# A change to a kernel

A Trainium2 kernel in raw Bass. Each change is traced through the code before it is run; then its result is given, and at the end why.

## The inputs

From the reference program:

~~~python
D_MODEL = 1024
BATCH = 1
SEQ = 512
DEPTH = 2
DEC_BATCH = 1
DEC_SEQ = 64
PAST_LEN = 512
CHUNK = 64
N_A_LAYERS = DEPTH // 2
N_B_LAYERS = DEPTH - N_A_LAYERS
M_HEADS = 8
M_DV = D_MODEL // M_HEADS
M_DK = M_DV // 2
M_IN = 2 * M_HEADS * M_DK + 2 * D_MODEL + 2 * M_HEADS
A_HEADS = 8
A_DH = D_MODEL // (2 * A_HEADS)
N_BUCKETS = 32
MAX_DISTANCE = 128
Q_BLOCK = 128
D_FF = -(-8 * D_MODEL // (3 * 256)) * 256
EPS = 1e-6
NEG_BIG = -1e30
kernel_name = 'yoco_mlstm_diffattn_stream_step'
_drawn_inputs = setup_inputs
def setup_inputs(seed: int = 0) -> dict:
    key = jax.random.key(seed)
    ks = jax.random.split(key, 40)
    def nrm(k, shape, scale):
        return jax.random.normal(k, shape, jnp.float32) * scale
    def gain(k, shape):
        return 1.0 + nrm(k, shape, 0.02)
    fan = D_MODEL ** -0.5
    b_in = nrm(ks[12], (N_A_LAYERS, M_HEADS), 0.1)
    b_f = jnp.linspace(3.0, 6.0, M_HEADS, dtype=jnp.float32)[None, :] + nrm(ks[13], (N_A_LAYERS, M_HEADS), 0.1)
    return {
        'x_prompt': nrm(ks[0], (BATCH, SEQ, D_MODEL), 1.0),
        'x_sample': nrm(ks[1], (DEC_BATCH, DEC_SEQ, D_MODEL), 1.0),
        'c_prompt': nrm(ks[2], (BATCH, D_MODEL), 1.0),
        'c_sample': nrm(ks[3], (DEC_BATCH, D_MODEL), 1.0),
        'state_mlstm_C': nrm(ks[4], (N_A_LAYERS, DEC_BATCH, M_HEADS, M_DK, M_DV), 0.1),
        'state_mlstm_n': nrm(ks[5], (N_A_LAYERS, DEC_BATCH, M_HEADS, M_DK), 0.1),
        'state_mlstm_m': jax.random.uniform(ks[6], (N_A_LAYERS, DEC_BATCH, M_HEADS), jnp.float32, 0.0, 2.0),
        'cache_k': nrm(ks[7], (DEC_BATCH, PAST_LEN, A_HEADS, 2, A_DH), 1.0),
        'cache_v': nrm(ks[8], (DEC_BATCH, PAST_LEN, A_HEADS, 2 * A_DH), 1.0),
        'ada_w': nrm(ks[9], (DEPTH, D_MODEL, 6 * D_MODEL), 0.5 * fan),
        'ada_b': nrm(ks[10], (DEPTH, 6 * D_MODEL), 0.02),
        'norm_g': gain(ks[11], (DEPTH, 2, D_MODEL)),
        'mlstm_w_in': nrm(ks[14], (N_A_LAYERS, D_MODEL, M_IN), fan),
        'mlstm_b_gates': jnp.concatenate([b_in, b_f], axis=-1),
        'mlstm_head_g': gain(ks[15], (N_A_LAYERS, M_HEADS, M_DV)),
        'mlstm_w_out': nrm(ks[16], (N_A_LAYERS, D_MODEL, D_MODEL), fan),
        'kv_norm_g': gain(ks[17], (D_MODEL,)),
        'w_k': nrm(ks[18], (D_MODEL, D_MODEL), fan),
        'w_v': nrm(ks[19], (D_MODEL, D_MODEL), fan),
        'k_norm_g': gain(ks[20], (A_DH,)),
        'attn_w_q': nrm(ks[21], (N_B_LAYERS, D_MODEL, D_MODEL), fan),
        'q_norm_g': gain(ks[22], (N_B_LAYERS, A_DH)),
        'attn_lambda': nrm(ks[23], (N_B_LAYERS, 4, A_DH), 0.1),
        'attn_head_g': gain(ks[24], (N_B_LAYERS, 2 * A_DH)),
        'attn_w_o': nrm(ks[25], (N_B_LAYERS, D_MODEL, D_MODEL), fan),
        'rel_bias': nrm(ks[26], (N_BUCKETS, A_HEADS), 0.5),
        'ffn_w_gate': nrm(ks[27], (DEPTH, D_MODEL, D_FF), fan),
        'ffn_w_up': nrm(ks[28], (DEPTH, D_MODEL, D_FF), fan),
        'ffn_w_down': nrm(ks[29], (DEPTH, D_FF, D_MODEL), D_FF ** -0.5),
    }
def setup_inputs(seed=0):
    import zlib
    import numpy as np
    out = dict(_drawn_inputs(seed))
    spreads = {}
    factors = {'mlstm_head_g': 8.0,
     'kv_norm_g': 2.85,
     'k_norm_g': 2.943,
     'q_norm_g': 8.0,
     'attn_head_g': 99.202,
     'cache_v': 35.438}
    for name, (base, spread) in spreads.items():
        noise = np.random.default_rng([zlib.crc32(name.encode()), seed]).standard_normal(out[name].shape)
        drawn = base * np.exp(spread * noise) if base else spread * noise
        out[name] = __import__('jax').numpy.asarray(drawn.astype(out[name].dtype))
    for name, factor in factors.items():
        out[name] = (out[name] * factor).astype(out[name].dtype)
    return out
~~~

## The kernel

This version passes the check below. Parts that the changes do not touch are left out, as marked.

~~~python
import math
from contextlib import ExitStack
import numpy as np
import concourse.bass as bass
from concourse import mybir
F32 = mybir.dt.float32
F32R = mybir.dt.float32r
ALU = mybir.AluOpType
ACT = mybir.ActivationFunctionType
AX = mybir.AxisListType
P = 128
D = 1024
KT = D // P
TP, TS = 512, 64
T = TP + TS
HT = T // 2
# ... lines 17 to 23 left out
FH = FT // 2
MK = FH // 2
PAST = 512
EPS = 1e-6
# ... lines 28 to 53 left out
BUF = [0, 1, 0, 1, 0, 0, 1]
SHIFT = [0, 0, 1, 0, 1, 0, 1]
N_IN, N_FFN0, N_KV, N_FFN1 = range(4)
# ... lines 57 to 59 left out
OUT_PARTS = tuple((pair, part) for part in range(2) for pair in range(4))
# ... lines 61 to 68 left out
    def wait(self, but=0):
        self.eng.wait_ge(self.sem, self.turns + (self.n - but))
def loop(eng, count, body, steps=None, per_turn=0):
# ... lines 72 to 81 left out
        steps.n, steps.turns = start + per_turn * count, 0
def build(nc, x_in, cond, consts, small, oh_line, table, w_stream, w_down, ada_w, c0n_in, kcache, vcache,
          line_dram, y_out, cp_out, cs_out, m_out, k_out, vp_out, vs_out):
    with ExitStack() as ctx:
        sem = lambda name: ctx.enter_context(nc.semaphore(name))
        psum = ctx.enter_context(nc.psum_tensor("psum", [P, 8, 512], F32))
# ... lines 88 to 101 left out
        raw = new("raw", [P, 2, FH * P])
        w_parts = [[new(f"w_{part}{s}", [P, FH, P], F32R) for part in ("hi", "lo")] for s in range(2)]
# ... lines 104 to 111 left out
        rstd = new("rstd", [P, T])
        tmp = new("tmp", [P, 6, T])
# ... lines 114 to 123 left out
        xr = at("xr", [P, KT, T], buf_at[1])
# ... lines 125 to 127 left out
        w_q1 = [at(f"w_q1_{part}", [P, KT, P], off + n * KT * P * 4, F32R) for n, part in enumerate(("hi", "lo"))]
# ... lines 129 to 186 left out
        mean_sq = cst[:, C_MEAN:C_MEAN + 1].broadcast_to([P, P])
        LAMC, VEC = tiny[:, 0:1], tiny[:, 1:2]
        halves = lambda bank, lo=0, n=HT: psum[:, bank:bank + 2, lo:lo + n]
        as2 = lambda ap: ap.rearrange("p (a b) -> p a b", a=2)
        def head_part(part, h, c0=0, c1=T):
# ... lines 192 to 194 left out
        mod_first = sem("mod_first")
# ... lines 196 to 202 left out
        raw_in = [sem(f"raw_in{s}") for s in range(2)]
        hi_split, lo_split = sem("hi_split"), sem("lo_split")
# ... lines 205 to 207 left out
        sq_ready, acc_done, ms_ready, ms_read, y0_ready, rstd_ready = (
            sem(n) for n in ("sq_ready", "acc_done", "ms_ready", "ms_read", "y0_ready", "rstd_ready"))
# ... lines 210 to 212 left out
        dve_step, act_step, pool_step = sem("dve_step"), sem("act_step"), sem("pool_step")
# ... lines 214 to 230 left out
        lam_dot, lam_exp, xr_ready = sem("lam_dot"), sem("lam_exp"), sem("xr_ready")
# ... lines 232 to 244 left out
        def w_block(d, name):
            if name in SUM_NO:
                return w_sum4[:, :, :] if name == "S4" else w_sum[:, SUM_NO[name] - 1]
            tiles = raw[:, (d + int(name[1]) - 1) % 2, :].rearrange("p (k c) -> p k c", c=P)
# ... lines 249 to 274 left out
        hv = rstd
        rcol = tiny[:, 120:125]
        zcol, ycol, tcol = tiny[:, 125:130], tiny[:, 130:135], tiny[:, 135:140]
        mx, nmx, den, rec = (tiny[:, c:c + 6].rearrange("p (g c) -> p g c", c=2) for c in (140, 146, 152, 158))
        lam4 = tiny[:, 164:168]
# ... lines 280 to 288 stand in the diff
        block = ctx.enter_context(nc.Block())
        def wait_evac(eng, u0, i=0):
            if u0 // 2 > 0:
                eng.wait_ge(evac[u0 % 2], i + u0 // 2)
# ... lines 293 to 295 left out
        def _(sp):
            def load_unit(u0, i=0):
                src, blocks = (w_down, FH) if is_down(u0) else (w_stream, KT)
                if u0 >= 2:
                    sp.wait_ge(lo_split, i * 2 + (u0 - 1))
                sp.dma_start(raw[:, u0 % 2, 0:blocks * P], src[i * 2 + stream_index(u0)]).then_inc(raw_in[u0 % 2], 16)
# ... lines 302 to 306 left out
            def load_quad(q, parts):
# ... lines 308 to 311 left out
                for j in parts:
                    sp.dma_start(ada_quad[:, j].rearrange("p k c -> p (k c)"), ada_w[ADA_QUADS + 4 * q + j]).then_inc(quad_in, 16)
            def load_pairs(u0, pairs, ada0=None):
                def pair(i):
                    for j in range(2):
                        load_unit(u0 + j, i)
                        if ada0 is not None:
# ... lines 319 to 321 left out
            sp.dma_start(oh_sb[:, :], oh_line).then_inc(line_in, 16)
            sp.dma_start(tab_sb[:, :], table).then_inc(line_in, 16)
            for c in range(4):
                sp.dma_start(x[:, 2 * c:2 * c + 2, :], x_in[:, 2 * c:2 * c + 2, :]).then_inc(x_in_sem[c], 16)
# ... lines 326 to 331 stand in the diff
                    sp.dma_start(line_dram[:, 0, :], line_sb[:, :]).then_inc(line_stored, 16)
                if g >= 6:
# ... lines 334 to 341 stand in the diff
            for a in range(2):
                if a == 0:
                    sp.wait_ge(c_zero, 1)
                sp.dma_start(c0n[a * DK:(a + 1) * DK, :, a, :], c0n_in[:, a::2, :]).then_inc(c0n_loaded, 16)
            for u in (3, 4):
                load_unit(u)
# ... lines 348 to 356 left out
            for h in range(H):
                load_unit(U_V + h)
# ... lines 359 to 361 left out
            def load_four(u0, q):
                for j in range(4):
                    load_unit(u0 + j)
# ... lines 365 to 381 left out
            for u in range(55, 63):
                load_unit(u)
# ... lines 384 to 389 left out
            for u in range(85, 93):
                load_unit(u)
# ... lines 392 to 408 left out
            for u in range(U_AK, U_AQ + 3):
                load_unit(u)
                if u == U_AK + 2:
                    load_head(0)
            def load_out(n):
                pair, part = OUT_PARTS[n]
                u, m, c = U_AO + n, stream_index(U_AO) + 2 * pair, 512 * part
                sp.wait_ge(lo_split, u - 1)
                sp.dma_start(raw[:, u % 2, 0:KT * P].rearrange("p (u n) -> p u n", u=2),
                             w_stream[m:m + 2, :, c:c + 512].rearrange("u p n -> p u n")).then_inc(raw_in[u % 2], 16)
# ... lines 419 to 421 left out
            for h in range(1, H):
                load_unit(U_AQ + 2 + h) if h < H - 2 else load_out(h - (H - 2))
# ... lines 424 to 433 left out
            for hf in range(2):
# ... lines 435 to 439 left out
                for n in range(1, KT // 2 + (hf == 0)):
                    sp.wait_ge(sum_ready, 16 * hf + 4 * n)
                    sp.wait_ge(ring_lo, 28 * hf + 7 * n - 5)
                    load_unit(d + 2 * n)
                    sp.wait_ge(ring_lo, 28 * hf + 7 * n - 4)
                    load_unit(d + 2 * n + 1)
# ... lines 446 to 459 stand in the diff
                pool.wait_ge(hi_split, i * 2 + (u0 + 1))
                w = n * P // pieces
                for c in range(0, n * P, w):
                    last = pool.tensor_tensor(lo[:, c:c + w], src[:, c:c + w], hi[:, c:c + w].bitcast(F32), ALU.subtract)
                last.then_inc(lo_split, 1)
            def split_pairs(u0, pairs):
                def pair(i):
                    split_unit(u0, i)
                    split_unit(u0 + 1, i)
# ... lines 469 to 471 left out
            last.then_inc(cs_zero, 1)
            for tile in c_sb:
                pool.memset(tile[:, :, :], 0.0)
# ... lines 475 to 481 stand in the diff
                split_pairs(u0, pairs)
            for h in range(-1, H):
                split_unit(U_AQ + 3 + h, pieces=4)
# ... lines 485 to 508 left out
            split_unit(120)
            split_pairs(121, 2)
            def sum_blocks(hf, n):
                d = U_FFN1 + hf * FFN_HALF + 2 * FH + 2 * n
                done, lo = 16 * hf + 4 * n, 28 * hf + 7 * n
                for j in range(2):
                    pool.wait_ge(raw_in[(d + j) % 2], 16 * ((d + j) // 2 + 1))
                separate(pool)
                for name, a, b, op, j in (("S1", "A21", "A22", ALU.add, 4), ("S2", "S1", "A11", ALU.subtract, 3),
                                          ("S3", "A11", "A21", ALU.subtract, 5), ("S4", "A12", "S2", ALU.subtract, 6)):
                    if n + hf > 0:
                        pool.wait_ge(ring_lo, lo - 7 + j + 1)
# ... lines 521 to 523 left out
                for j in range(2):
                    if n > 0:
                        product_used(pool, hf, 7 * n - (1, 5)[j])
                    src = raw[:, (d + j) % 2, 2 * MK * P:FH * P]
                    pool.tensor_scalar(w_last[j][:, 0], src, 1.0, 0.0, ALU.mult, ALU.add).then_inc(hi_split, 1)
                    pool.wait_ge(hi_split, d + j + 1)
                    pool.tensor_tensor(w_last[j][:, 1], src, w_last[j][:, 0].bitcast(F32), ALU.subtract).then_inc(lo_split, 1)
# ... lines 531 to 541 left out
        def _(pe):
            mm = pe.matmul
            def project(u0, i, parts, nk=KT, shift=0, ready=None, bank=None, k0=0, k1=None, weights=None, free=None):
# ... lines 545 to 547 left out
                if k0 == 0:
                    pe.wait_ge(lo_split, i * 2 + (u0 + 1))
# ... lines 550 to 564 left out
            def matvec(rows, w, done):
                for k in range(KT):
                    for j in range(4):
                        r = slice(32 * j, 32 * j + 32)
                        last = mm(by_unit(rows[r]), cs_col(k), w(k)[:, :, r], start=(k == 0), stop=(k == KT - 1))
                last.then_inc(done, 1)
            def modulate(p):
                for half in range(2):
                    pe.wait_ge(ada_in[half], 16 * (p + 1))
# ... lines 574 to 578 left out
            def project_values(u0, a, tails, ada0=None, between=None, free=None, banks=(range(TT), range(TT))):
                parts = act[BUF[a]]
                for nh in range(2):
                    for kp in range(4):
                        u = u0 + 4 * nh + kp
                        s = u % 2
                        pe.wait_ge(lo_split, u + 1)
                        for kk in range(2):
                            k = 2 * kp + kk
                            for tt in range(TT):
# ... lines 589 to 597 left out
                                for n, (wp, ap) in enumerate(SPLIT3):
                                    w = w_parts[s][wp][:, 4 * kk:4 * kk + 4].rearrange("p k c -> p (k c)")
                                    last = mm(psum[:, banks[nh][tt], :], parts[ap][:, k, t0:t0 + P], w,
                                              start=(k == 0 and n == 0), stop=(k == KT - 1 and n == 2))
                        last.then_inc(unit_done, 1)
                        if ada0 is not None and kp % 2 == 1:
                            modulate(ada0 + 2 * nh + kp // 2)
                        if between is not None:
                            between(4 * nh + kp)
            def norm_sums(n):
                pe.wait_ge(acc_done, 8 * n + 8)
                for half in range(2):
                    last = mm(psum[:, 6 + half, 0:HT], mean_sq,
                              tmp[:, 1, half * HT:(half + 1) * HT], start=True, stop=True)
                last.then_inc(ms_ready, 1)
            pe.wait_ge(line_in, 32)
            for half in range(2):
                n = LINE // 2
# ... lines 616 to 622 stand in the diff
                for u in range(2):
# ... lines 624 to 641 stand in the diff
            for p in range(1, 4):
                project(U_Q + 2 * p, 0, act[0])
                project(U_Q + 2 * p + 1, 0, act[0])
                modulate(p)
            def columns():
# ... lines 647 to 652 left out
                mm(psum[:, 6, 80:120], one_col[0:H].broadcast_to([H, P]), ends, start=True, stop=True)
                for h in range(H):
                    o, c = DK * (h % 2), 120 + 4 * (h // 2)
                    last = mm(psum[o:o + DK, 6, c:c + 4], ident[0:H, h:h + 1].broadcast_to([H, DK]), wend, start=True, stop=True)
# ... lines 657 to 678 left out
            def core_scores(h):
# ... lines 680 to 682 left out
                for j in range(4):
                    mm(psum[:, 2, j * P:(j + 1) * P], k[:, j * P:(j + 1) * P], q[:, j * P:(j + 1) * P], start=True, stop=True)
                mm(psum[0:TS, 3, 0:TS], k[:, TP:T], q[:, TP:T], start=True, stop=True).then_inc(s_ready, 1)
# ... lines 686 to 754 left out
            def out_pair(hf, n):
# ... lines 756 to 786 left out
                pe.wait_ge(lo_split, d + 1)
                last_tile(0, 0, b1)
                pe.wait_ge(lo_split, d + 2)
# ... lines 790 to 848 left out
            def head_sums(c0, i=0):
# ... lines 850 to 853 left out
                else:
                    pe.wait_ge(rstd_ready, 3)
# ... lines 856 to 885 left out
            pe.wait_ge(ms_read, 2)
            pe.wait_ge(y0_ready, 2)
# ... lines 888 to 892 left out
            last.then_inc(ms_ready, 1)
# ... lines 894 to 917 left out
            def query_part(n, i0, i1):
                u = U_AQ + n
                if i0 == 0:
                    pe.wait_ge(lo_split, u + 1)
# ... lines 922 to 927 left out
                for i in range(i0, i1):
                    half, j = divmod(i, 3 * KT)
# ... lines 930 to 943 left out
            def query_sums_sample(n, late=False):
                if n >= 2:
                    pe.wait_ge(at_ready, 5 * n - 6 + late)
                mm(psum[:, 4, 384:448], cst[:, C_BLK:C_BLK + P], ksq[:, TP:T], start=True, stop=True).then_inc(kms_ready, 1)
# ... lines 948 to 993 left out
            def att_sums_sample(h, late=False):
                pe.wait_ge(o_out, h + 1)
                pe.wait_ge(at_ready, min(5 * H, 5 * h + 6 + late))
                mm(psum[:, 4, 448:512], mean_sq, tmp[:, 0, TP:T], start=True, stop=True).then_inc(oms_ready, 1)
            def out_part(f):
                n, c = divmod(f, 4)
                u, j, half = U_AO + n, c // 2, c % 2
                pe.wait_ge(lo_split, u + 1)
# ... lines 1002 to 1017 left out
            def out_tile(n, j, k, bank, start, last_k=False):
                u, part = U_AO + n, OUT_PARTS[n][1]
# ... lines 1020 to 1025 left out
            parts = iter(range(16))
            for g in range(5 * H + 3):
# ... lines 1028 to 1058 left out
                if g > 5 * H - 10:
                    out_part(next(parts))
            att_sums(H - 1)
            att_sums_sample(H - 1)
            for f in parts:
                out_part(f)
            pe.wait_ge(lo_split, U_AO + 5)
# ... lines 1066 to 1073 left out
            for n, banks in ((5, 4), (6, 4), (7, 0)):
                pe.wait_ge(lo_split, U_AO + n + 1)
# ... lines 1076 to 1081 left out
            ffn_last()
        @block.scalar
        def _(sa):
            steps = Steps(sa, act_step)
# ... lines 1086 to 1094 stand in the diff
                af(tmp[:, 0, :], x[:, i * 2 + m0, :], ACT.Square).then_inc(sq_ready, 1)
            def norm_guess(n):
                sa.wait_ge(ms_read, n + 1 + (n > N_KV))
                af(rstd[:, :], tmp[:, 2, :], ACT.Abs_reciprocal_sqrt).then_inc(y0_ready, 1)
            def shift_hi(a, c):
                af(act[BUF[a]][0][:, :, T:TW], mod[:, c * KT:(c + 1) * KT, :], ACT.Copy).then_inc(hi_ready[a], 1)
            def scaled_hi(a, scale, m0, i=0):
                m = i * 2 + m0
                for g, c0, c1 in grp:
                    last = af(act[BUF[a]][0][:, m, c0:c1], x[:, m, c0:c1], ACT.Copy, scale=scale(m, g))
# ... lines 1105 to 1110 left out
            for tile, k0, k1 in ((cs_tiles[0], 0, 4), (cs_tiles[1], 4, 7), (cs_tiles[2], 7, 8)):
                af(tile[:, :, 0:2], cs_in[:, k0:k1, :], ACT.Silu).then_inc(silu_ready, 1)
            sa.preload_act_table(ACT.Abs_reciprocal_sqrt)
            for m in range(KT):
# ... lines 1115 to 1121 stand in the diff
                for g, c0, c1 in grp:
                    last = af(xr[:, m, c0:c1], xr[:, m, c0:c1], ACT.Identity, scale=gain[:, 0, m, g:g + 1], bias=mod[:, m, g:g + 1])
# ... lines 1124 to 1129 stand in the diff
               bias=sml[32:32 + H, S_BG:S_BG + 1]).then_inc(evac[0], 1)
            sa.preload_act_table_set("natural_log_exp_and_others")
            sa.wait_ge(absf_ready, 1)
            steps(af(row(R_T), row(R_T), ACT.Exp, scale=-1.0))
            steps.wait()
            af(row(R_T), row(R_T), ACT.Ln, bias=one_col[0:H]).then_inc(log_ready, 1)
            for m in range(8):
                u = U_Q + m
                sa.wait_ge(unit_done, u + 1)
                af(as2(qk[:, m, :]), halves(2 * (u % 2)), ACT.Copy, scale=1.0 if m < 4 else DK ** -0.5).then_inc(evac[u % 2], 1)
# ... lines 1140 to 1142 left out
                if m == 3:
                    sa.wait_ge(rows_ready, 1)
                    steps(af(row(R_W, P), row(R_W, P), ACT.Exp))
                    af(row(R_FLOOR), row(R_MU), ACT.Exp, scale=-1.0).then_inc(floor_ready, 1)
# ... lines 1147 to 1149 left out
            def mixer_values(nh):
                sa.wait_ge(unit_done, U_V + 4 * nh + 4)
                for tt in (0, 1, 4) if nh == 0 else (4, 0, 1):
                    r = slice(0, P) if tt < 4 else slice(TS, P)
                    n = P if tt < 4 else TS
                    last = af(vm[0:n, tt, 4 * nh:4 * nh + 4, 0:P], psum[r, tt, :].rearrange("p (h e) -> p h e", h=4), ACT.Copy)
# ... lines 1156 to 1159 left out
            def decay(g):
                sa.wait_ge(dec_masked, g + 1)
                for h in range(4 * g, 4 * g + 4):
                    for j in range(TT):
                        n = P if j < 4 else TS
                        e = dec[0:n, h, j * P:j * P + n]
                        last = af(e, e, ACT.Exp, bias=acol[0:n, j, h:h + 1])
# ... lines 1167 to 1174 left out
            def core_squares(h):
                sa.wait_ge(den_read, h + 1)
                for j in range(TT):
                    n = P if j < 4 else TS
                    b, c = (6, 129 * j) if j < 3 else (7, 129 * (j - 3))
                    last = af(hn[j], psum[0:n, b, c:c + P], ACT.Square, accum_out=ssq[0:n, j:j + 1])
                last.then_inc(ssq_ready, 1)
            def core_guess(h):
                sa.wait_ge(z_ready, h + 1)
                af(y5, z5, ACT.Abs_reciprocal_sqrt).then_inc(fy_ready, 1)
# ... lines 1185 to 1189 left out
            def gated_hi(h):
                sa.wait_ge(vn_ready, h + 1)
                af(act[1][0][:, h, 0:T], hv[:, :], ACT.Copy).then_inc(hi_ready[A_HN], 1)
            for h in range(H + 1):
# ... lines 1194 to 1204 left out
                if h < H:
                    u = U_O + h
                    sa.wait_ge(unit_done, u + 1)
                    af(as2(sg[:, h % 2, :]), halves(0), ACT.Sigmoid).then_inc(evac[u % 2], 1)
# ... lines 1209 to 1231 left out
            def hidden(c0, u0):
                def tile(i, first=False):
# ... lines 1234 to 1241 left out
                    af(hid[0][:, i, :], tmp[:, 5, :], ACT.Copy).then_inc(hhi_ready, 1)
                tile(0, first=c0 == 0)
                loop(sa, FH - 1, lambda i: tile(i + 1))
            def ring_part(hf, g):
# ... lines 1246 to 1249 left out
                else:
                    u = d + int(name[1]) - 1
                    sa.wait_ge(raw_in[u % 2], 16 * (u // 2 + 1))
                ring_free(sa, hf, g)
                af(w_ring[:, (g + 2) % 4, 0], w_block(d, name), ACT.Copy).then_inc(ring_hi, 1)
            def hidden_mixed(hf):
                c0, u0 = FH * (2 + hf), U_FFN1 + hf * FFN_HALF
                def tile(i, odd, between=(), first=False):
# ... lines 1258 to 1269 left out
                    af(hid[0][:, i, :], tmp[:, 5 if odd else 1, :], ACT.Copy).then_inc(hhi_ready, 1)
                def two_tiles(i, between=()):
                    tile(i * 2 + 1, True)
                    for m, row_ in enumerate((0, 1)):
                        sa.wait_ge(mix_sum, i * 3 + (3 * MK * hf + 1 + 2 * m))
                        af(mix_hi[:, 2 * m:2 * m + 2, i, :], as2(tmp[:, row_, :]), ACT.Copy).then_inc(mix_hi_ready, 1)
# ... lines 1276 to 1280 left out
                for g in range(7 * (KT // 2)):
                    n, j = divmod(g, 7)
                    if j == 0:
# ... lines 1284 to 1288 left out
                        af(tmp[:, 0, 0:HT], psum[:, (4, 7)[n % 2], 0:HT], ACT.Copy).then_inc(first_kept, 1)
# ... lines 1290 to 1301 left out
            def kq_square(c, u):
# ... lines 1303 to 1311 left out
                af(ksq[:, :], kq, ACT.Square).then_inc(ksq_ready, 1)
            def kq_guess(c):
                sa.wait_ge(kz_ready, c + 1)
                af(tmp[:, 3, :], tmp[:, 2, :], ACT.Abs_reciprocal_sqrt).then_inc(ky_ready, 1)
            norm_guess(N_KV)
            sa.wait_ge(ms_read, N_KV + 2)
            af(ycol, zcol, ACT.Abs_reciprocal_sqrt).then_inc(y0_ready, 1)
# ... lines 1319 to 1335 left out
            def query_z(n):
# ... lines 1337 to 1339 left out
                af(zq[:, 0:TP], psum[:, 6, :], ACT.Identity, bias=EPSC).then_inc(kz_ready, 1)
            def query_guess(n):
# ... lines 1342 to 1344 left out
                af(yq[:, :], yq[:, :], ACT.Exp, scale=-0.5).then_inc(ky_ready, 1)
# ... lines 1346 to 1371 left out
            def out_prompt(h):
                af(tmp[:, 5, 0:TP], psum[:, 5, :], ACT.Copy).then_inc(o_out, 1)
# ... lines 1374 to 1376 left out
                af(tmp[:, 0, :], tmp[:, 5, :], ACT.Square).then_inc(osq_ready, 1)
# ... lines 1378 to 1382 left out
            def z_prompt(h):
                af(tmp[:, 1, 0:TP], psum[:, 6, :], ACT.Identity, bias=EPSC, scale=D / P).then_inc(oz_ready, 1)
            def head_guess(h):
# ... lines 1386 to 1388 left out
                af(tmp[:, 2, :], tmp[:, 2, :], ACT.Exp, scale=-0.5).then_inc(oy_ready, 1)
            def head_hi(h):
# ... lines 1391 to 1397 left out
                af(head_part(0, h), o_place[h][:, :], ACT.Copy, scale=ahg).then_inc(hi_ready[A_O], 1)
# ... lines 1399 to 1455 left out
        def _(ve):
# ... lines 1457 to 1459 left out
            tt_, ts_, stt = ve.tensor_tensor, ve.tensor_scalar, ve.scalar_tensor_tensor
            def set_gain(n, c):
                return stt(out=gain[:, n], in0=mod[:, 8 * c:8 * c + 8, :], scalar=1.0,
                           in1=sml[:, S_NG + 16 * n:S_NG + 16 * n + 16].rearrange("p (m g) -> p m g", g=2),
                           op0=ALU.add, op1=ALU.mult)
            def modulation(n0, n1, done, norm=None):
                p, units = (n0 - ADA_START) // 2, n1 - n0
                cols = rstd[:, 0:32 * units]
# ... lines 1468 to 1485 left out
            def newton(y, z, t, out):
                steps(tt_(t, y, y, ALU.mult))
                steps.wait()
                steps(stt(out=t, in0=t, scalar=-0.5, in1=z, op0=ALU.mult, op1=ALU.mult))
                steps.wait()
                return stt(out=out, in0=t, scalar=1.5, in1=y, op0=ALU.add, op1=ALU.mult)
            def norm_rstd(n):
                ve.wait_ge(ms_ready, n + 1 + (n > N_KV))
                ts_(as2(tmp[:, 2, :]), halves(6), EPS, None, ALU.add).then_inc(ms_read, 1)
                ve.wait_ge(ms_read, n + 1 + (n > N_KV))
                ve.wait_ge(y0_ready, n + 1 + (n > N_KV))
                newton(rstd[:, :], tmp[:, 2, :], tmp[:, 3, :], rstd[:, :]).then_inc(rstd_ready, 1)
                ve.wait_ge(rstd_ready, n + 1)
            def acc_clear(sums=0):
                if sums:
                    ve.wait_ge(ms_ready, sums)
                steps(ve.memset(tmp[:, 1, :], 0.0))
                steps.wait()
            def acc_tile(n, m0, i=0):
# ... lines 1505 to 1512 stand in the diff
                    ALU.subtract).then_inc(lo_ready[a], 1)
            def scaled_lo(a, scale, m0, i=0):
                m = i * 2 + m0
                ve.wait_ge(hi_ready[a], i * 2 + (m0 + 1 + SHIFT[a]))
                for g, c0, c1 in grp:
                    last = stt(out=act[BUF[a]][1][:, m, c0:c1], in0=x[:, m, c0:c1], scalar=scale(m, g),
                               in1=act[BUF[a]][0][:, m, c0:c1].bitcast(F32), op0=ALU.mult, op1=ALU.subtract)
# ... lines 1520 to 1523 left out
            def residual(u0, c, norm=None, feeds=()):
                def pair(i):
                    for j in range(2):
                        s, m = (u0 + j) % 2, i * 2 + j
                        ve.wait_ge(unit_done, i * 2 + (u0 + j + 1))
                        for half, a0, a1, g in parts3:
                            xs = x[:, m, half * HT + a0:half * HT + a1]
                            last = stt(out=xs, in0=psum[:, 2 * s + half, a0:a1], scalar=mod[:, i * 2 + (8 * c + j), g:g + 1],
# ... lines 1532 to 1535 left out
                        for a, scale in feeds:
                            scaled_lo(a, scale, j, i)
                        if norm is not None:
                            acc_tile(norm, j, i)
                loop(ve, KT // 2, pair)
            def hidden(c0, u0, q0=None):
                def tile(i, first=False):
# ... lines 1543 to 1546 left out
                    tt_(as2(tmp[:, 2, :]), halves(2), as2(rstd[:, :]), ALU.mult).then_inc(evac[1], 1)
# ... lines 1548 to 1551 left out
                    tt_(as2(tmp[:, 3, :]), halves(0), as2(rstd[:, :]), ALU.mult).then_inc(evac[0], 1)
                    ve.wait_ge(evac[0], i + ((u0 + 1) // 2 + 1))
                    ve.wait_ge(sg_ready, i + (c0 + 1))
                    for g, a0, a1 in grp:
                        last = stt(out=tmp[:, 5, a0:a1], in0=tmp[:, 3, a0:a1], scalar=shift_sb[:, 1, g:g + 1],
# ... lines 1557 to 1560 left out
                    tt_(hid[1][:, i, :], tmp[:, 5, :], hid[0][:, i, :].bitcast(F32), ALU.subtract).then_inc(hid_ready, 1)
# ... lines 1562 to 1566 left out
                if q0 is None:
                    loop(ve, FH - 1, lambda i: tile(i + 1))
                else:
                    if q0 > 0:
                        modulation_four(q0 - 1)
                    loop(ve, (FH - 1) // 2, two_tiles)
# ... lines 1573 to 1586 stand in the diff
                steps(ve.transpose(first_cols[m % 2], first_rows(m)))
                steps.wait()
                steps(tt_(mod[:, m:m + KT + 1:KT, :], by_unit(first_cols[m % 2])[:, :, 0:2],
                          sml[:, S_ADAB:S_ADAB + 4 * KT].rearrange("p (a m g) -> p a m g", a=2, g=2)[:, :, m, :], ALU.add))
                steps.wait()
                stt(out=gain[:, 0, m, :], in0=mod[:, KT + m, :], scalar=1.0, in1=sml[:, S_NG + 2 * m:S_NG + 2 * m + 2],
                    op0=ALU.add, op1=ALU.mult).then_inc(mod_first, 1)
            def first_lo(m):
# ... lines 1595 to 1605 stand in the diff
            steps.wait()
            ve.reduce_sum(lam4[:, 0:2], tmp[:, 4, 0:128].rearrange("p (a d) -> p a d", a=2), AX.X).then_inc(lam_dot, 1)
            steps(ve.memset(vm[TS:P, 4], 0.0))
# ... lines 1609 to 1611 left out
            stt(out=row(R_T), in0=row(R_F), scalar=-1.0, in1=row(R_F), op0=ALU.mult, op1=ALU.max).then_inc(absf_ready, 1)
            ve.wait_ge(log_ready, 1)
            steps(stt(out=row(R_F), in0=row(R_F), scalar=0.0, in1=row(R_T), op0=ALU.min, op1=ALU.subtract))
# ... lines 1615 to 1619 left out
            steps(tt_(row(R_A), row(R_IG), row(R_B), ALU.subtract))
            steps.wait()
            for c0, c1, m0 in ((0, TP, 0.0), (TP, T, sml[0:H, S_M0:S_M0 + 1])):
                steps(ve.tensor_tensor_scan(row(R_MU, c0, c1), row(R_A, c0, c1), row(R_A, c0, c1), m0, ALU.max, ALU.max))
# ... lines 1624 to 1626 left out
            for j in range(1, 4):
                steps(ts_(row(R_W, j * P, (j + 1) * P), row(R_NEG, j * P, (j + 1) * P), row(R_NEG, j * P - 1, j * P), None, ALU.subtract))
# ... lines 1629 to 1637 left out
            steps(stt(out=LAMC, in0=lam4[:, 3:4], scalar=-LAM_INIT, in1=lam4[:, 2:3], op0=ALU.add, op1=ALU.subtract))
# ... lines 1639 to 1744 left out
            def gated_lo(h):
                ve.wait_ge(vn_ready, h + 1)
                ve.wait_ge(hi_ready[A_HN], h + 1)
                tt_(act[1][1][:, h, 0:T], hv[:, :], act[1][0][:, h, 0:T].bitcast(F32), ALU.subtract).then_inc(lo_ready[A_HN], 1)
# ... lines 1749 to 1780 left out
            def kq_raw(c, u):
# ... lines 1782 to 1787 left out
                tt_(as2(kf[:, c % 2, :]), halves(2 * s), as2(rstd[:, :]), ALU.mult).then_inc(evac[s], 1)
            def kq_mean(c):
# ... lines 1790 to 1794 left out
                ts_(as2(tmp[:, 2, :]), halves(6), EPS, None, ALU.add).then_inc(kz_ready, 1)
# ... lines 1796 to 1802 left out
            def kq_scale(c, root):
                steps.wait()
                dst, g = (kt_sb[c][:, :], sml[:, S_KG:S_KG + 1]) if c < H else (q_sb[:, (c - H) % 2, :], qgs)
                stt(out=dst, in0=kf[:, c % 2, :], scalar=g, in1=root, op0=ALU.mult, op1=ALU.mult).then_inc(k_ready, 1)
# ... lines 1807 to 1830 left out
            ve.wait_ge(ms_ready, N_KV + 2)
            ts_(zcol, psum[:, 4, 0:TT], EPS, None, ALU.add).then_inc(ms_read, 1)
            ve.wait_ge(ms_read, N_KV + 2)
            ve.wait_ge(y0_ready, N_KV + 2)
# ... lines 1835 to 1852 left out
            def query_first(n):
# ... lines 1854 to 1856 left out
                tt_(kf[:, n % 2, 0:HT], psum[:, 7, 0:HT], rstd[:, 0:HT], ALU.mult).then_inc(q_half_read, 1)
            def query_second(n):
# ... lines 1859 to 1861 left out
                tt_(kf[:, n % 2, HT:T], psum[:, 7, 0:HT], rstd[:, HT:T], ALU.mult).then_inc(evac[u % 2], 1)
# ... lines 1863 to 1889 left out
            def head_lo(h):
                ve.wait_ge(hi_ready[A_O], h + 1)
                stt(out=head_part(1, h), in0=o_place[h][:, :], scalar=ahg, in1=head_part(0, h).bitcast(F32),
                    op0=ALU.mult, op1=ALU.subtract).then_inc(lo_ready[A_O], 1)
            def part_to_x(f):
                n, c = divmod(f, 4)
                m, half = 2 * OUT_PARTS[n][0] + c // 2, c % 2
# ... lines 1897 to 1964 left out
            def ring_rest(hf, g):
# ... lines 1966 to 1968 left out
                tt_(w[:, 1], w_block(d, PRODUCTS[j]), w[:, 0].bitcast(F32), ALU.subtract).then_inc(ring_lo, 1)
            def hidden_mixed(hf):
                c0, u0 = FH * (2 + hf), U_FFN1 + hf * FFN_HALF
                even, odd = as2(tmp[:, 1, :]), as2(tmp[:, 5, :])
                def tile(i, is_odd, gate_parts=(), up_parts=(), sums=None, first=False):
# ... lines 1974 to 1977 left out
                    tt_(as2(tmp[:, 2, :]), halves(bank), as2(rstd[:, :]), ALU.mult).then_inc(first_gate if first else evac[1], 1)
# ... lines 1979 to 1983 left out
                    tt_(as2(tmp[:, 3, :]), halves(0), as2(rstd[:, :]), ALU.mult).then_inc(evac[0], 1)
# ... lines 1985 to 1996 left out
                    tt_(hid[1][:, i, :], h, hid[0][:, i, :].bitcast(F32), ALU.subtract).then_inc(hid_ready, 1)
                def two_tiles(i, gate_parts=(), up_parts=()):
                    done = lambda n: i * 2 + (2 * MK * hf + n)
                    summed = lambda n: i * 3 + (3 * MK * hf + n)
                    def first_sums():
                        mix = as2(tmp[:, 0, :])
                        tt_(mix[:, 0], even[:, 1], even[:, 0], ALU.subtract)
                        tt_(mix[:, 1], odd[:, 1], even[:, 1], ALU.subtract).then_inc(mix_sum, 1)
                    tile(i * 2 + 1, True, sums=first_sums)
                    ve.wait_ge(mix_sum, summed(1))
                    tt_(even[:, 1], as2(tmp[:, 0, :])[:, 1], even[:, 0], ALU.add).then_inc(mix_sum, 1)
                    ve.wait_ge(mix_sum, summed(2))
                    tt_(even[:, 0], odd[:, 0], even[:, 1], ALU.subtract).then_inc(mix_sum, 1)
                    ve.wait_ge(mix_hi_ready, done(1))
                    tt_(mix_lo[:, 0:2, i, :], as2(tmp[:, 0, :]), mix_hi[:, 0:2, i, :].bitcast(F32), ALU.subtract).then_inc(mix_lo_ready, 1)
                    ve.wait_ge(mix_hi_ready, done(2))
                    tt_(hid_both[:, :, i * 2, HT:T], even, mix_hi[:, 2:4, i, :].bitcast(F32), ALU.subtract).then_inc(mix_lo_ready, 1)
# ... lines 2014 to 2169 left out
~~~

## The check

Each version is built for the chip and then run in the instruction-level simulator with its race detector on. The run must end, and the outputs must be finite and agree with the reference within bounds. A version can fail by a data race, a semaphore race, a deadlock, NaN or inf, wrong values, a read of memory that it has not written, or a refusal by the build. The simulator fills memory that was never written with NaN and refuses most reads of bytes that still belong to an earlier tile.

## Change 1, to the kernel above

~~~diff
--- before.py
+++ after.py
@@ -280,9 +280,10 @@
         EPSC = tiny[:, 170:171]
         qgs, ahg = tiny[:, 168:169], tiny[:, 169:170]
         shift_sb = tiny[:, 172:176].rearrange("p (s g) -> p s g", g=2)
-        first_rows = lambda g: psum[:, 4 + g % 4, 0:64]
+        first_rows = lambda g: psum[:, 6 + g % 2, 0:64]
         pair_rows = lambda p, n=1: psum[:, 5, 64 * (p % 8):64 * (p % 8) + 64 * n]
         quad_rows = psum[:, 4, 0:4 * 32]
+        first_ms, first_norm = (psum[:, b:b + 2, 0:HT] for b in (6, 4))
         first_cols = [tmp[:, 5, 64 * c:64 * c + 64] for c in (1, 2)]
         quad_cols = tmp[:, 0, 0:4 * 32]
         by_unit = lambda ap: ap.rearrange("p (u c) -> p u c", c=32)
@@ -326,6 +327,8 @@
             for c0, c1 in ((C_ID, C_MEAN + 1), (C_BLK, C_HEAD), (C_OHC, NCONST)):
                 sp.dma_start(cst[:, c0:c1], consts[:, c0:c1]).then_inc(params_ready, 16)
             sp.dma_start(sml[:, :], small).then_inc(params_ready, 16)
+            for u in range(2):
+                load_unit(u)
             for g in range(KT):
                 if g == 6:
                     sp.wait_ge(line_done, 2)
@@ -334,8 +337,6 @@
                     sp.wait_ge(first_mv, g - 5)
                 sp.dma_start(ada_first[:, g % 6].rearrange("p u k c -> p u (k c)"),
                              ada_w[g:g + KT + 1:KT].rearrange("u p n -> p u n")).then_inc(ada_first_in[g], 16)
-                if g < 2:
-                    load_unit(g)
             load_unit(2)
             load_ada(16)
             load_ada(17)
@@ -446,14 +447,14 @@
         @block.gpsimd
         def _(pool):
             steps = Steps(pool, pool_step)
-            def split_unit(u0, i=0, parts=None, used=None, pieces=1):
+            def split_unit(u0, i=0, used=None, pieces=1):
                 s, n = u0 % 2, (FH if is_down(u0) else KT)
                 src = raw[:, s, 0:n * P]
-                hi, lo = ((parts or w_parts[s])[part][:, 0:n].rearrange("p k c -> p (k c)") for part in range(2))
+                hi, lo = (w_parts[s][part][:, 0:n].rearrange("p k c -> p (k c)") for part in range(2))
                 pool.wait_ge(raw_in[s], i * 16 + 16 * (u0 // 2 + 1))
                 if used:
                     used()
-                elif u0 >= 2 and parts is None:
+                elif u0 >= 2:
                     pool.wait_ge(unit_done, i * 2 + (u0 - 1))
                 separate(pool)
                 pool.tensor_scalar(hi, src, 1.0, 0.0, ALU.mult, ALU.add).then_inc(hi_split, 1)
@@ -475,7 +476,7 @@
             pool.memset(c0n[:, :, :, :], 0.0).then_inc(c_zero, 1)
             split_unit(0)
             split_unit(1)
-            split_unit(2, parts=w_q1)
+            pool.wait_ge(lo_split, 3)
             split_pairs(3, 26)
             pool.wait_ge(state_stored, 128)
             for u0, pairs in ((55, 4), (63, 11), (85, 4), (93, 9)):
@@ -616,7 +617,13 @@
                 mm(psum[0:H, 2 + half, 0:n], tab_sb[:, :], oh_sb[:, half * n:(half + 1) * n],
                    start=True, stop=True).then_inc(line_mm, 1)
             pe.wait_ge(params_ready, 64)
-            norm_sums(N_IN)
+            pe.wait_ge(sq_ready, KT)
+            for half in range(2):
+                mm(first_ms[:, half], mean_sq, tmp[:, 3, half * HT:(half + 1) * HT], start=True, stop=False)
+            pe.wait_ge(acc_done, KT)
+            for half in range(2):
+                last = mm(first_ms[:, half], mean_sq, tmp[:, 1, half * HT:(half + 1) * HT], start=False, stop=True)
+            last.then_inc(ms_ready, 1)
             def first_step(k):
                 if k == 0:
                     pe.wait_ge(line_done, 2)
@@ -624,18 +631,18 @@
                     project(u, 0, act[0], ready=(lo_ready[A_IN], 1), k0=k, k1=k + 1 if k < KT - 1 else None)
             def first_pair(g):
                 pe.wait_ge(ada_first_in[g], 16)
-                if g >= 4:
-                    pe.wait_ge(mod_first, g - 3)
-                elif g == 2:
+                if g >= 2:
+                    pe.wait_ge(mod_first, g - 1)
+                elif g == 0:
                     pe.wait_ge(ms_read, 1)
                 matvec(first_rows(g), lambda k: ada_first[:, g % 6, :, k, :], first_mv)
             pe.wait_ge(silu_ready, 3)
-            for g in range(4):
+            for g in range(3):
                 first_pair(g)
             for g in range(KT):
                 first_step(g)
-                if g < 4:
-                    first_pair(g + 4)
+                if g + 3 < KT:
+                    first_pair(g + 3)
             pe.wait_ge(mod_first, KT)
             project(U_Q + 1, 0, act[0], weights=w_q1)
             modulate(0)
@@ -1086,9 +1093,9 @@
             af = sa.activation
             grp = ((0, 0, TP), (1, TP, T))
             def first_square(m):
-                if m >= 3:
-                    sa.wait_ge(acc_done, m - 2)
-                af(tmp[:, (0, 3, 4)[m % 3], :], x[:, m, :], ACT.Square).then_inc(sq_ready, 1)
+                if m >= 4:
+                    sa.wait_ge(acc_done, m - 3)
+                af(tmp[:, (0, 3, 4)[m % 3] if m else 1, :], x[:, m, :], ACT.Square).then_inc(sq_ready, 1)
             def square_tile(n, m0, i=0):
                 sa.wait_ge(acc_done, i * 2 + (8 * n + m0))
                 separate(sa)
@@ -1115,7 +1122,10 @@
                 if m % 2 == 0:
                     sa.wait_ge(x_in_sem[m // 2], 16)
                 first_square(m)
-            norm_guess(N_IN)
+            sa.wait_ge(ms_ready, 1)
+            steps(af(first_norm, first_ms, ACT.Abs_reciprocal_sqrt, bias=EPSC))
+            steps.wait()
+            af(as2(tmp[:, 2, :]), first_norm, ACT.Square, scale=math.sqrt(0.5)).then_inc(y0_ready, 1)
             for m in range(KT):
                 sa.wait_ge(xr_ready, m + 1)
                 sa.wait_ge(mod_first, m + 1)
@@ -1124,6 +1134,8 @@
                 last.then_inc(xm_ready, 1)
                 sa.wait_ge(xm_ready, m + 1)
                 af(act[0][0][:, m, 0:T], xr[:, m, :], ACT.Copy).then_inc(hi_ready[A_IN], 1)
+            sa.wait_ge(raw_in[0], 32)
+            af(w_q1[0][:, :, :].rearrange("p k c -> p (k c)"), raw[:, 0, 0:KT * P], ACT.Copy).then_inc(hi_split, 1)
             sa.wait_ge(unit_done, 1)
             af(as2(row(R_IG)), psum[0:H, 0:2, 0:HT], ACT.Identity, bias=sml[0:H, S_BG:S_BG + 1])
             af(as2(row(R_F)), psum[32:32 + H, 0:2, 0:HT], ACT.Identity,
@@ -1505,8 +1517,7 @@
                 ve.wait_ge(sq_ready, i * 2 + (8 * n + m0 + 1))
                 if 8 * n + m0 > 0:
                     ve.wait_ge(acc_done, i * 2 + (8 * n + m0))
-                sq = tmp[:, (0, 3, 4)[m0 % 3] if n == N_IN else 0, :]
-                tt_(tmp[:, 1, :], tmp[:, 1, :], sq, ALU.add).then_inc(acc_done, 1)
+                tt_(tmp[:, 1, :], tmp[:, 1, :], tmp[:, 0, :], ALU.add).then_inc(acc_done, 1)
             def shift_lo(a, c):
                 ve.wait_ge(hi_ready[a], 1)
                 tt_(act[BUF[a]][1][:, :, T:TW], mod[:, 8 * c:8 * c + 8, :], act[BUF[a]][0][:, :, T:TW].bitcast(F32),
@@ -1573,14 +1584,20 @@
             steps(ve.memset(tiny[:, :], 0.0))
             steps.wait()
             steps(ve.memset(EPSC, EPS))
-            acc_clear()
             for half in range(2):
                 ve.wait_ge(line_mm, half + 1)
                 n = LINE // 2
                 ve.tensor_copy(line_sb[:, half * n:(half + 1) * n], psum[0:H, 2 + half, 0:n]).then_inc(line_done, 1)
-            for m in range(KT):
-                acc_tile(N_IN, m)
-            norm_rstd(N_IN)
+            for m in range(1, KT - 1):
+                ve.wait_ge(sq_ready, m + 1)
+                if m > 1:
+                    ve.wait_ge(acc_done, m - 1)
+                tt_(tmp[:, 1, :], tmp[:, 1, :], tmp[:, (0, 3, 4)[m % 3], :], ALU.add).then_inc(acc_done, 1 if m < KT - 2 else 3)
+            ve.wait_ge(y0_ready, 1)
+            stt(out=as2(tmp[:, 2, :]), in0=first_ms, scalar=EPS, in1=as2(tmp[:, 2, :]), op0=ALU.add, op1=ALU.mult).then_inc(ms_read, 1)
+            ve.wait_ge(ms_read, 1)
+            stt(out=first_norm, in0=as2(tmp[:, 2, :]), scalar=1.5, in1=first_norm, op0=ALU.subtract, op1=ALU.mult).then_inc(rstd_ready, 1)
+            ve.wait_ge(rstd_ready, 1)
             ve.wait_ge(params_ready, 64)
             def first_modulation(m):
                 ve.wait_ge(first_mv, m + 1)
@@ -1595,11 +1612,14 @@
                 ve.wait_ge(hi_ready[A_IN], m + 1)
                 tt_(act[0][1][:, m, 0:T], xr[:, m, :], act[0][0][:, m, 0:T].bitcast(F32), ALU.subtract).then_inc(lo_ready[A_IN], 1)
             for m in range(KT):
-                tt_(xr[:, m, :], x[:, m, :], rstd[:, :], ALU.mult).then_inc(xr_ready, 1)
+                stt(out=as2(xr[:, m, :]), in0=as2(x[:, m, :]), scalar=-1.0, in1=first_norm, op0=ALU.mult, op1=ALU.mult).then_inc(xr_ready, 1)
                 first_modulation(m)
                 if m >= 1:
                     first_lo(m - 1)
             first_lo(KT - 1)
+            ve.wait_ge(hi_split, 3)
+            tt_(*(t.rearrange("p k c -> p (k c)") for t in (w_q1[1][:, :, :], raw[:, 0:1, 0:KT * P], w_q1[0][:, :, :].bitcast(F32))),
+                ALU.subtract).then_inc(lo_split, 1)
             lp = sml[:, S_LAM:S_LAM + 256].rearrange("p (a d) -> p a d", a=4)
             for n in range(2):
                 steps(tt_(tmp[:, 4, 64 * n:64 * n + 64], lp[:, 2 * n], lp[:, 2 * n + 1], ALU.mult))
~~~

### Trace

1. Inventory, in diff order.
 - `first_rows` goes from banks 4..7 to banks 6,7; new `first_ms` (banks 6,7) and `first_norm` (banks 4,5), each [P,2,288].
 - SP issues units 0 and 1 before the `ada_first` loop.
 - `split_unit` loses `parts`; Pool no longer splits unit 2, it waits `lo_split` 3.
 - PE norm sum becomes two accumulating pairs, over `tmp[3]` and `tmp[1]`; `first_pair` waits change, lead 4 becomes 3.
 - ACT: square 0 goes to `tmp[1]`; `norm_guess(N_IN)` becomes two activations; ACT makes `w_q1[0]` and increments `hi_split`.
 - DVE: clear removed, six adds, a new Newton step, `xr` from `first_norm`, and `w_q1[1]` with `lo_split`.

2. Square slots. m=0 goes to tmp 1; m=1..7 go to 3,4,0,3,4,0,3. ACT m=4 waits `acc_done` 1, which is the add of m=1 that read tmp 3. m=5 waits 2 (tmp 4, m=2). m=6 waits 3 (tmp 0, m=3). m=7 waits 4 (tmp 3, m=4). Squares 0..3 use four fresh tiles. No slot is overwritten early.

3. Adds. `range(1, KT - 1)` gives m=1..6. m=1 waits `sq_ready` 2, so squares 0 and 1 are in place and the removed memset is not missed. m=2 waits `acc_done` 1; m=6 waits 5. Increments are five of 1, then 3: total 8. Later waits of the form `8 * n + m0` start at 8 and still agree. ACT's highest wait here is 4, so the jump from 5 to 8 meets nothing early.

4. Is `then_inc(acc_done, 3)` legal on a Vector instruction? The Trainium skill overview says compute semaphores increment by 1, worded beside the 16 of a DMA. No printed line of the old kernel has a compute increment above 1. The printed code does not show a builder check against it. The question stays open as a small risk.

5. Sum. Squares 0..6 are in tmp 1, square 7 in tmp 3. PE waits `sq_ready` 8, does start=True into banks 6 and 7, waits `acc_done` 8, then start=False. One group per bank and no matmul between: the bits set by the first are those the second adds onto, by the skill's PSUM rules. Each output is 288 fp32 in one bank. `mean_sq` supplies the mean as before.

6. Newton. ACT waits `ms_ready` 1 and writes y = (ms+EPS)^-1/2 to banks 4,5; `steps.wait()` holds the Square until that lands. The Square gives y²/2 in `tmp[2]`. DVE, after `y0_ready` 1: tmp2 = (ms+EPS)·y²/2. After `ms_read` 1: `first_norm` = (tmp2 − 1.5)·y, which is −rstd. `xr` multiplies by −1 and by it, so the sign returns. Each DVE instruction has one PSUM input, and writes fp32. `rstd_ready` 1 guards the reads. Each of the four counters still ends the phase at 1.

7. Is EPSC written before ACT uses it as bias? DVE memsets `tiny`, waits, then memsets EPSC; the old `acc_clear` wait is gone. But the adds follow in the same strict FIFO, many instructions and several semaphore waits later. ACT's use lies behind `ms_ready`, behind `acc_done` 8, behind DVE's last add. The skill warns about adjacent same-engine read-after-write; here the consumer is far down the chain through two other engines. A detector that insisted on an explicit wait per write would also object to the kernel's loops where only `last` increments. Accepted as ordered.

8. Bank conflicts. PE's first write of rows in bank 6 is `first_pair(0)`, behind `ms_read` 1, which fires when DVE finished reading `first_ms`; ACT had read it before `y0_ready`. g=1 in bank 7 follows in PE order. g=2 waits `mod_first` 1, so modulation 0 has read bank 6; g=3 waits 2; g=7 waits 6, and rows 5 of bank 7 are consumed. DVE reads of banks 4,5 for `xr` run beside PE writes in 0..3,6,7 only. `modulate(0)` later uses bank 5 (`pair_rows`), but PE has waited `mod_first` 8, and DVE issues `xr` 7 before modulation 7, whose internal waits come after it. ACT leaves banks 4,5 at `y0_ready`. No overlap.

9. Deadlock in the pair pipeline? PE runs pairs 0,1,2, then step 0. Pair 2 needs modulation 0, which needs `first_mv` 1. Step g needs `first_lo(g)`, which sits after modulation g+1, so `first_mv` g+2. Before step g, pairs through g+2 are issued: g=0 has 3, g=4 has 7, g=6 has all 8. The loop `if g + 3 < KT` issues pairs 3..7. SP's g=6 and g=7 loads wait `first_mv` 1 and 2, both met before step 0. It progresses.

10. Could ACT's `hi_split` increment satisfy Pool's wait for unit 1, `hi_split` 2? ACT reaches it only after `mod_first` 8 in its loop. That needs pair 7, which PE issues after step 0, and step 0's projections wait `lo_split` 1 and 2. Pool must therefore have finished both splits. `hi_split` is 2 then, ACT makes it 3, and DVE waits 3 and makes `lo_split` 3. Pool waits that before unit 3, whose `hi_split` 4 is its own. Increments are totally ordered.

11. `raw` slot 0. `load_unit(2)` waits `lo_split` 1; ACT waits `raw_in[0]` 32, two transfers in succession. `load_unit(4)` waits `lo_split` 3, after both the ACT read and the DVE read. PE's `weights=w_q1` projection is unit 2 and waits `lo_split` 3. ACT makes the copy before the gate evacuation, waiting on nothing from PE's unit 2, so no cycle. Pool's unit 3 still waits `unit_done` 2 for `w_parts[1]`.

12. Shapes of the new subtract: `raw[:, 0:1, 0:KT*P]` is [P,1,1024] and flattens to [P,1024]; both `w_q1` parts flatten to the same. All start at partition 0. FH*P is 1408, so the slice is inside. The F32R output holds the rounded copy, as the Pool split gave. `math` is imported. Printed callers of `split_unit` pass no `parts`. Aliases of `w_q1` sit in omitted lines; the old write could happen earlier than the new one, and both precede the same PE read.

13. Weighing. Arithmetic, slots, banks and semaphore orders all close. The riskiest new access is `first_norm` in banks 4,5, closed by `pe.wait_ge(mod_first, KT)` before `modulate(0)`; the shared `hi_split` is closed by step 0's `lo_split` waits. What remains is the increment of 3 and unseen lines. Forecast: it should pass.

Verdict before the run: it passes the check (chance of passing: 84 in 100).

### Result

The version passed the check. It also gave the right result on a Trainium2 chip.

## Why change 1 passed

A near version failed with a data race:

~~~text
PsumBankConflict: PSUM bank conflict (core 0): PE WRITE(psum) and the earlier Activation READ(psum) both use PSUM bank 4, partitions 0-31, and nothing orders them: the earlier instruction is Activation instruction #13 and engine PE is only synchronized with Activation instructions through #11.
Prior Instruction I-9166 : ACT Activation wait:S[act_step]>=1 out=[dt.float32@tmp_61_set+1152:[[3456, 128], [1, 576]]] in=[dt.float32@psum_set+2176:[[4096, 128], [512, 2], [1, 288]], 0, 0.7071067811865476, 0] func=ActivationFunctionType.Square  update:S[y0_ready]++1
[cut]
~~~

From that version to this one:

~~~diff
--- before.py
+++ after.py
@@ -281,8 +281,8 @@
         qgs, ahg = tiny[:, 168:169], tiny[:, 169:170]
         shift_sb = tiny[:, 172:176].rearrange("p (s g) -> p s g", g=2)
-        first_rows = lambda g: psum[:, 4 + g % 4, 0:64]
+        first_rows = lambda g: psum[:, 6 + g % 2, 0:64]
         pair_rows = lambda p, n=1: psum[:, 5, 64 * (p % 8):64 * (p % 8) + 64 * n]
         quad_rows = psum[:, 4, 0:4 * 32]
-        first_ms, first_norm = (psum[:, b:b + 2, 128:128 + HT] for b in (6, 4))
+        first_ms, first_norm = (psum[:, b:b + 2, 0:HT] for b in (6, 4))
         first_cols = [tmp[:, 5, 64 * c:64 * c + 64] for c in (1, 2)]
         quad_cols = tmp[:, 0, 0:4 * 32]
@@ -632,6 +632,8 @@
             def first_pair(g):
                 pe.wait_ge(ada_first_in[g], 16)
-                if g >= 4:
-                    pe.wait_ge(mod_first, g - 3)
+                if g >= 2:
+                    pe.wait_ge(mod_first, g - 1)
+                elif g == 0:
+                    pe.wait_ge(ms_read, 1)
                 matvec(first_rows(g), lambda k: ada_first[:, g % 6, :, k, :], first_mv)
             pe.wait_ge(silu_ready, 3)
~~~

The easiest place to break was PSUM bank sharing. ACT writes `first_norm` in banks 4,5 and reads it back for the Square; DVE reads it for `xr` until m=7.

In the near version, `first_rows` was `4 + g % 4`, and `first_pair(0)` had no wait on the norm phase. PE's row write in bank 4 therefore had no order against ACT's Square. The message names bank 4, that Square (Activation #13, updating `y0_ready`), and PE synchronized only through #11. #11 is likely the eighth square, after three Silu tiles.

Here `6 + g % 2` takes the rows out of banks 4,5. They now share banks 6,7 with `first_ms`, so g=0 has `pe.wait_ge(ms_read, 1)`. DVE gives that increment on its own read of `first_ms`, after `y0_ready`, which follows ACT's read. From g=2, `mod_first` g-1 shows that the rows of g-2 were read. `modulate(0)` comes after `mod_first` 8 and the unit 2 projection's `lo_split` 3, which comes after `first_lo(7)` and so after `xr` 7.

The rule, on the PSUM page and in the message: two engines need an order for one bank and quadrant, whatever the columns. The near version's columns 128 to 415 did not help. The chip run passed for this version; the near version on a chip: not run.

The trace in hindsight. Step 8 decided it: rows in banks 6,7 behind `ms_read` 1, then `mod_first` g-1, with banks 4,5 left alone until `modulate(0)`. Its close through `mod_first` 8 has a stronger partner in step 11: `lo_split` 3 also stands before `modulate(0)`.

The result settles the doubt of step 4, since `then_inc(acc_done, 3)` was built and ran, 5 + 3 giving 8. It also settles step 7's ordering of EPSC for this checker.

Step 7 rested partly on a guess about the detector. Step 12 rested on the left-out aliases of `w_q1`, and step 8 on the left-out lines in the body of `modulate`.

To carry over. When a change keeps an intermediate in PSUM, list by bank every engine that reads or writes it, and find for each next user of that bank, at any column, the wait that follows the last read.
